# Shortening the start of the projection phase, the evacuation of the sample value columns and the last output store in the hybrid attention step kernel

A Trainium2 kernel in Tile, reviewed for correctness before it was run.

## The reference

~~~python
import jax
import jax.numpy as jnp
from jax import lax
import numpy as np
D_MODEL = 1024
BATCH = 1
SEQ = 1024
DEPTH = 1
DEC_BATCH = 1
DEC_SEQ = 64
PAST_LEN = 512
CHUNK = 64
LEFT_CHUNKS = 8
BAND = 512
N_HEADS_SB = 8
N_HEADS_CB = 8
HEAD_DIM = 64
WIDTH_SB = 512
WIDTH_CB = 512
REL_CLIP = 128
Q_BLOCK = 128
EPS = 1e-6
NEG_INF = -1e30
ATTN_SCALE = 0.125
IN_COLS = 6144
SPLIT_POINTS = (512, 1024, 1536, 2048, 2560, 3072, 3584, 4096, 5120)
kernel_name = "hybrid_stickbreak_chunkband_stream_step"
def rms_norm(x, w):
    xf = x.astype(jnp.float32)
    ms = jnp.mean(xf * xf, axis=-1, keepdims=True)
    return (xf * lax.rsqrt(ms + EPS)).astype(x.dtype) * w
def project(x, norm_w, w_in, q_norm_w, k_norm_w):
    h = rms_norm(x, norm_w) @ w_in
    sb_q, sb_k, sb_v, sb_z, cb_q, cb_k, cb_v, cb_z, g_sb, g_cb = jnp.split(h, SPLIT_POINTS, axis=-1)
    lead = x.shape[:-1]
    sb_q = sb_q.reshape(lead + (N_HEADS_SB, HEAD_DIM))
    sb_k = sb_k.reshape(lead + (N_HEADS_SB, HEAD_DIM))
    sb_v = sb_v.reshape(lead + (N_HEADS_SB, HEAD_DIM))
    cb_q = rms_norm(cb_q.reshape(lead + (N_HEADS_CB, HEAD_DIM)), q_norm_w)
    cb_k = rms_norm(cb_k.reshape(lead + (N_HEADS_CB, HEAD_DIM)), k_norm_w)
    cb_v = cb_v.reshape(lead + (N_HEADS_CB, HEAD_DIM))
    return sb_q, sb_k, sb_v, sb_z, cb_q, cb_k, cb_v, cb_z, g_sb, g_cb
def stick_breaking(q, k, v, q_pos, k_pos):
    z = jnp.einsum("bqhd,bkhd->bhqk", q, k).astype(jnp.float32) * ATTN_SCALE
    causal = k_pos[None, :] < q_pos[:, None]
    log_beta = jax.nn.log_sigmoid(z)
    log_keep = jnp.where(causal, jax.nn.log_sigmoid(-z), 0.0)
    suffix = lax.cumsum(log_keep, axis=3, reverse=True) - log_keep
    w = jnp.where(causal, jnp.exp(log_beta + suffix), 0.0)
    return jnp.einsum("bhqk,bkhd->bqhd", w.astype(v.dtype), v)
def band_attention(q, k, v, q_pos, k_pos, rel_bias):
    s = jnp.einsum("...qhd,...khd->...hqk", q, k).astype(jnp.float32) * ATTN_SCALE
    rel = jnp.clip(q_pos[..., :, None] - k_pos[..., None, :], -REL_CLIP, REL_CLIP) + REL_CLIP
    bias = jnp.moveaxis(rel_bias[:, rel], 0, -3).astype(jnp.float32)
    mask = (k_pos >= 0)[..., None, None, :]
    s = jnp.where(mask, s + bias, NEG_INF)
    p = jax.nn.softmax(s, axis=-1).astype(v.dtype)
    return jnp.einsum("...hqk,...khd->...qhd", p, v)
def chunk_band(kv, nc):
    b = kv.shape[0]
    kc = kv.reshape((b, nc, CHUNK) + kv.shape[2:])
    kp = jnp.pad(kc, ((0, 0), (LEFT_CHUNKS, 0), (0, 0), (0, 0), (0, 0)))
    return jnp.concatenate([kp[:, o:o + nc] for o in range(LEFT_CHUNKS + 1)], axis=2)
def merge(x, o_sb, z_sb, o_cb, z_cb, g_sb, g_cb, w_proj_sb, w_proj_cb, w_out):
    lead = x.shape[:-1]
    b_sb = (o_sb.reshape(lead + (WIDTH_SB,)) * jax.nn.silu(z_sb)) @ w_proj_sb
    b_cb = (o_cb.reshape(lead + (WIDTH_CB,)) * jax.nn.silu(z_cb)) @ w_proj_cb
    h = jax.nn.sigmoid(g_sb) * b_sb + jax.nn.sigmoid(g_cb) * b_cb
    return x + h @ w_out
def setup_inputs(seed: int = 0) -> dict:
    key = jax.random.key(seed)
    ks = jax.random.split(key, 14)
    f = jnp.float32
    r = min(BAND, PAST_LEN)
    def nrm(k, shape, scale):
        return jax.random.normal(k, shape, f) * scale
    return {
        "x_prompt": nrm(ks[0], (BATCH, SEQ, D_MODEL), 1.0),
        "x_sample": nrm(ks[1], (DEC_BATCH, DEC_SEQ, D_MODEL), 1.0),
        "cache_sb_k": nrm(ks[2], (DEPTH, DEC_BATCH, PAST_LEN, N_HEADS_SB, HEAD_DIM), 1.0),
        "cache_sb_v": nrm(ks[3], (DEPTH, DEC_BATCH, PAST_LEN, N_HEADS_SB, HEAD_DIM), 1.0),
        "cache_cb_k": nrm(ks[4], (DEPTH, DEC_BATCH, r, N_HEADS_CB, HEAD_DIM), 1.0),
        "cache_cb_v": nrm(ks[5], (DEPTH, DEC_BATCH, r, N_HEADS_CB, HEAD_DIM), 1.0),
        "norm_w": 1.0 + nrm(ks[6], (DEPTH, D_MODEL), 0.05),
        "w_in": nrm(ks[7], (DEPTH, D_MODEL, IN_COLS), D_MODEL ** -0.5),
        "q_norm_w": 1.0 + nrm(ks[8], (DEPTH, HEAD_DIM), 0.05),
        "k_norm_w": 1.0 + nrm(ks[9], (DEPTH, HEAD_DIM), 0.05),
        "rel_bias": nrm(ks[10], (DEPTH, N_HEADS_CB, 2 * REL_CLIP + 1), 0.5),
        "w_proj_sb": nrm(ks[11], (DEPTH, WIDTH_SB, D_MODEL), WIDTH_SB ** -0.5),
        "w_proj_cb": nrm(ks[12], (DEPTH, WIDTH_CB, D_MODEL), WIDTH_CB ** -0.5),
        "w_out": nrm(ks[13], (DEPTH, D_MODEL, D_MODEL), D_MODEL ** -0.5),
    }
def reference(x_prompt, x_sample, cache_sb_k, cache_sb_v, cache_cb_k, cache_cb_v,
              norm_w, w_in, q_norm_w, k_norm_w, rel_bias, w_proj_sb, w_proj_cb, w_out):
    b, t, _ = x_prompt.shape
    tn = x_sample.shape[1]
    p = cache_sb_k.shape[2]
    r = cache_cb_k.shape[2]
    nc = t // CHUNK
    nb = t // Q_BLOCK
    keep = min(BAND, t)
    pos_p = jnp.arange(t)
    qpos_blocks = pos_p.reshape(nb, Q_BLOCK)
    cb_qpos = pos_p.reshape(nc, CHUNK)
    cb_kpos = (jnp.arange(nc)[:, None] - LEFT_CHUNKS) * CHUNK + jnp.arange((LEFT_CHUNKS + 1) * CHUNK)[None, :]
    sb_s_kpos = jnp.arange(p + tn)
    s_qpos = p + jnp.arange(tn)
    cb_s_kpos = p - r + jnp.arange(r + tn)
    y_p, y_s = x_prompt, x_sample
    sb_k_p, sb_v_p, cb_k_p, cb_v_p = [], [], [], []
    sb_k_s, sb_v_s, cb_k_s, cb_v_s = [], [], [], []
    for l in range(DEPTH):
        sq, sk, sv, sz, cq, ck, cv, cz, gs, gc = project(y_p, norm_w[l], w_in[l], q_norm_w[l], k_norm_w[l])
        qb = jnp.moveaxis(sq.reshape(b, nb, Q_BLOCK, N_HEADS_SB, HEAD_DIM), 1, 0)
        o_sb = lax.map(lambda a: stick_breaking(a[0], sk, sv, a[1], pos_p), (qb, qpos_blocks))
        o_sb = jnp.moveaxis(o_sb, 0, 1).reshape(b, t, N_HEADS_SB, HEAD_DIM)
        o_cb = band_attention(cq.reshape(b, nc, CHUNK, N_HEADS_CB, HEAD_DIM),
                              chunk_band(ck, nc), chunk_band(cv, nc),
                              cb_qpos, cb_kpos, rel_bias[l])
        o_cb = o_cb.reshape(b, t, N_HEADS_CB, HEAD_DIM)
        y_p_next = merge(y_p, o_sb, sz, o_cb, cz, gs, gc, w_proj_sb[l], w_proj_cb[l], w_out[l])
        sb_k_p.append(sk)
        sb_v_p.append(sv)
        cb_k_p.append(ck[:, t - keep:])
        cb_v_p.append(cv[:, t - keep:])
        sq2, sk2, sv2, sz2, cq2, ck2, cv2, cz2, gs2, gc2 = project(y_s, norm_w[l], w_in[l], q_norm_w[l], k_norm_w[l])
        k_all = jnp.concatenate([cache_sb_k[l].astype(sk2.dtype), sk2], axis=1)
        v_all = jnp.concatenate([cache_sb_v[l].astype(sv2.dtype), sv2], axis=1)
        o_sb2 = stick_breaking(sq2, k_all, v_all, s_qpos, sb_s_kpos)
        kb = jnp.concatenate([cache_cb_k[l].astype(ck2.dtype), ck2], axis=1)
        vb = jnp.concatenate([cache_cb_v[l].astype(cv2.dtype), cv2], axis=1)
        o_cb2 = band_attention(cq2, kb, vb, s_qpos, cb_s_kpos, rel_bias[l])
        y_s_next = merge(y_s, o_sb2, sz2, o_cb2, cz2, gs2, gc2, w_proj_sb[l], w_proj_cb[l], w_out[l])
        sb_k_s.append(sk2)
        sb_v_s.append(sv2)
        cb_k_s.append(ck2)
        cb_v_s.append(cv2)
        y_p, y_s = y_p_next, y_s_next
    return (y_p, y_s,
            jnp.stack(sb_k_p), jnp.stack(sb_v_p), jnp.stack(cb_k_p), jnp.stack(cb_v_p),
            jnp.stack(sb_k_s), jnp.stack(sb_v_s), jnp.stack(cb_k_s), jnp.stack(cb_v_s))
_drawn_inputs = setup_inputs
def setup_inputs(seed=0):
    import zlib
    import numpy as np
    out = dict(_drawn_inputs(seed))
    spreads = {}
    factors = {'cache_sb_k': 4.589, 'cache_cb_k': 3.275, 'q_norm_w': 8.0, 'rel_bias': 4.11}
    for name, (base, spread) in spreads.items():
        noise = np.random.default_rng([zlib.crc32(name.encode()), seed]).standard_normal(out[name].shape)
        drawn = base * np.exp(spread * noise) if base else spread * noise
        out[name] = jnp.asarray(drawn.astype(out[name].dtype))
    for name, factor in factors.items():
        out[name] = (out[name] * factor).astype(out[name].dtype)
    return out
~~~

## The kernel before

This version passed the check below.

Parts that the change does not touch are left out, as marked.

~~~python
from contextlib import ExitStack
import concourse.bass as bass
import concourse.tile as tile
from concourse import mybir
from concourse._compat import with_exitstack
from concourse.masks import make_identity
F32 = mybir.dt.float32
F32R = mybir.dt.float32r
AF = mybir.ActivationFunctionType
OP = mybir.AluOpType
AX = mybir.AxisListType
PS = bass.MemoryType.PSUM
DR = bass.MemoryType.DRAM
D = 1024
KT = 8
NP = 1024
NS = 64
T = NP + NS
NT = 9
PAST = 512
NPAIR = 4
EPS = 1e-6
BIG = 1e30
CH = [(0, 384), (384, 768), (768, 1088)]
HF = T // 2
XC = [(0, 256), (256, HF)]
@with_exitstack
def hybrid_step_kernel(ctx: ExitStack, tc: tile.TileContext, x_prompt, x_sample, c_sbk, c_sbv, c_cbk, c_cbv,
                       norm_w, w_in, q_norm_w, k_norm_w, rel_bias, w_proj_sb, w_proj_cb, w_out,
                       y_p, y_s, o_sbk_p, o_sbv_p, o_cbk_p, o_cbv_p, o_sbk_s, o_sbv_s, o_cbk_s, o_cbv_s):
    nc = tc.nc
    V, A, G, TE, SP = nc.vector, nc.scalar, nc.gpsimd, nc.tensor, nc.sync
# ... lines 33 to 37 left out
    o_sbk_p, o_sbv_p, o_cbk_p, o_cbv_p, o_sbk_s, o_sbv_s, o_cbk_s, o_cbv_s = (
        a[0, 0].rearrange("t h d -> t (h d)")
        for a in (o_sbk_p, o_sbv_p, o_cbk_p, o_cbv_p, o_sbk_s, o_sbv_s, o_cbk_s, o_cbv_s))
    y_p, y_s = y_p[0], y_s[0]
    def rdma(out, in_):
        out, in_ = (a if isinstance(a, bass.AP) else a[:] for a in (out, in_))
# ... lines 44 to 57 left out
    dram = ctx.enter_context(tc.tile_pool(name="dram", bufs=1, space=DR))
    d_sbv = dram.tile([T, 512], F32, name="d_sbv")
    d_dv = dram.tile([T + PAST, 512], F32, name="d_dv")
    d_cbv = dram.tile([T, 512], F32, name="d_cbv")
    d_qT = {b: [dram.tile([128, 2, T], F32R, name=f"d_q{b}T{p}") for p in range(NPAIR)] for b in ("sb", "cb")}
    d_kT = {b: [dram.tile([128, 2, T], F32R, name=f"d_k{b}T{p}") for p in range(NPAIR)] for b in ("sb", "cb")}
    d_cT = {b: [dram.tile([128, 2, PAST], F32R, name=f"d_c{b}T{p}") for p in range(NPAIR)] for b in ("sb", "cb")}
    d_z = {b: [dram.tile([128, T], F32, name=f"d_z{b}{p}") for p in range(NPAIR)] for b in ("sb", "cb")}
    d_g = {b: [dram.tile([128, T], F32, name=f"d_g{b}{u}") for u in range(KT)] for b in ("sb", "cb")}
    d_o = {b: [[dram.tile([128, w], F32, name=f"d_o{b}{p}{h}") for h, w in enumerate((768, T - 768))]
               for p in range(NPAIR)] for b in ("sb", "cb")}
    d_rb = [dram.tile([128, 768], F32, name=f"d_rb{h}") for h in range(8)]
    consts = ctx.enter_context(tc.tile_pool(name="consts", bufs=1))
    def pad(pool, n):
        pool.tile([128, n // 4], F32, name=f"pad{n}", bufs=1)
    pad(consts, 96)
    ident = consts.tile([128, 128], F32, name="ident")
    make_identity(nc, ident)
    pad(consts, 64)
    wpool = ctx.enter_context(tc.tile_pool(name="wp", bufs=2))
    class Weights:
        def __init__(self):
            self.src, self.raw, self.sp = {}, {}, {}
        def load(self, key, pool, src, shape, extra="", nx=1):
            raw = pool.tile(shape, F32, name="wraw" + extra, bufs=nx if extra else 2)
            SP.dma_start(raw, src)
            self.raw[key] = (raw, pool, shape, extra)
        def hi(self, key):
            raw, pool, shape, extra = self.raw[key]
            h = pool.tile(shape, F32R, name="whi" + extra, bufs=2)
            A.activation(h, raw, AF.Copy)
            self.sp[key] = (h, None)
        def lo(self, key, eng=None):
            raw, pool, shape, extra = self.raw.pop(key)
            h = self.sp[key][0]
            l = pool.tile(shape, F32R, name="wlo" + extra, bufs=2)
            (eng or G).tensor_tensor(out=l, in0=raw, in1=h[:].bitcast(F32), op=OP.subtract)
            self.sp[key] = (h, l)
        def split(self, key, eng=None):
            self.hi(key)
            self.lo(key, eng)
    W = Weights()
    def load_unit(j):
        c = units[j][1]
        W.load(("u", j), wpool, w_in[:, c:c + 128].rearrange("(k p) n -> p k n", p=128), [128, KT, 128])
    xpool = ctx.enter_context(tc.tile_pool(name="xn", bufs=1, side="right"))
    x0 = xpool.tile([128, 4, T], F32R, name="xa")
    xm = xpool.tile([128, 2, 4, T], F32R, name="xm")
    x3 = xpool.tile([128, 4, T], F32R, name="xb")
# ... lines 107 to 115 left out
    pairs += [("copy", 5120 + 128 * j, d_g["cb"][j:j + 2]) for j in range(0, 4, 2)]
    units = [("ev_act", 5120 + 128 * j, (AF.Copy, d_g["cb"][j])) for j in range(4, KT)]
    def put_t(dst, src):
        A.activation(dst[0], src, AF.Copy)
        V.tensor_tensor(out=dst[1], in0=src, in1=dst[0].bitcast(F32), op=OP.subtract)
    def make_t(tm, pool):
        x = lambda s, h, k, c: xhl[s][h][:, k, c * HF:(c + 1) * HF].bitcast(F32)
        def put(n, k, src):
            put_t([tm[n][s][:, k] for s in range(2)], src)
        def sub(a, b, k):
            d = pool.tile([128, HF], F32, name="d")
            V.tensor_tensor(out=d, in0=x(0, *a[:1], k, a[1]), in1=x(0, *b[:1], k, b[1]), op=OP.subtract)
            V.tensor_tensor(out=d, in0=d, in1=x(1, *a[:1], k, a[1]), op=OP.add)
            V.tensor_tensor(out=d, in0=d, in1=x(1, *b[:1], k, b[1]), op=OP.subtract)
            return d
        def less(h, c, d, k):
            e = pool.tile([128, HF], F32, name="d")
            V.tensor_tensor(out=e, in0=x(0, h, k, c), in1=d, op=OP.subtract)
            V.tensor_tensor(out=e, in0=e, in1=x(1, h, k, c), op=OP.add)
            return e
        def sums_of(k):
# ... lines 137 to 150 left out
    psF = ctx.enter_context(tc.tile_pool(name="af", bufs=2, space=PS))
    with ExitStack() as ph:
        sx = ExitStack()
        natx = sx.enter_context(tc.tile_pool(name="natx", bufs=2))
        pn = ph.enter_context(tc.tile_pool(name="pn", bufs=2, side="right"))
        p1x = ExitStack()
        p1 = p1x.enter_context(tc.tile_pool(name="p1", bufs=2))
        psA = ph.enter_context(tc.tile_pool(name="p1acc", bufs=1, space=PS))
        psT = ph.enter_context(tc.tile_pool(name="p1tr", bufs=2, space=PS))
        psK = ph.enter_context(tc.tile_pool(name="p1k", bufs=1, space=PS))
        TO = [8] + list(range(8))
        NB = [1024, 2560, 2816, 2048, 2304, 1280, 3072, 3328]
        nb = len(NB)
        xts, xns, hl, cks = {}, {}, {}, {}
        def load_x(t):
            xt = p1.tile([128, D], F32, name="xt", bufs=4)
            SP.dma_start(xt[:rows(t)], tok(x_prompt, x_sample, t))
            xts[t] = xt
        def load_nat(i, h):
            W.load((i, h), wpool if h == 0 else natx,
# ... lines 171 to 173 left out
        nw8 = pn.tile([8, 128], F32, name="nw8", bufs=1)
# ... lines 175 to 180 left out
        half = pn.tile([128, 8], F32, name="half", bufs=1)
        G.memset(half, -0.5)
        wqk = pn.tile([128, 2, 64], F32, name="wqk", bufs=1)
        rbs = {}
        def load_rb():
            rbs[0] = p1.tile([128, 8, 257], F32, name="ck", bufs=1)
            SP.dma_start(rbs[0], rel_bias[0:1].to_broadcast([128, 8, 257]))
        def make_rb(h):
            rb = rbs[0]
            rx = p1.tile([128, 768], F32, name="rx", bufs=3)
            V.tensor_scalar(rx[:, 0:512], rb[:, h, 256:257].to_broadcast([128, 512]), -1.0, None, op0=OP.mult)
            V.tensor_scalar(rx[:, 512:768], rb[:, h, 255::-1], -1.0, None, op0=OP.mult)
            SP.dma_start(d_rb[h], rx)
        def rsqrt(dst, src, scale, n):
            G.tensor_scalar(dst, src, scale, EPS, op0=OP.mult, op1=OP.add)
            G.tensor_tensor(out=dst, in0=dst, in1=half[:src.shape[0], :n], op=OP.pow)
        rst = {}
        def prep_s(t):
            r = rows(t)
            sq = p1.tile([128, D], F32, name="sq", bufs=1)
            ms = p1.tile([128, 1], F32, name="ms", bufs=4)
            rst[t] = p1.tile([128, 1], F32, name="rs", bufs=4)
            A.activation(sq[:r], xts[t][:r], AF.Square, accum_out=ms[:r])
            rsqrt(rst[t][:r], ms[:r], 1.0 / D, 1)
        def prep_a(t):
            r = rows(t)
            xt = xts.pop(t)
            xn = p1.tile([128, D], F32, name="xn", bufs=2)
            for c in (slice(0, 512), slice(512, D)):
                V.scalar_tensor_tensor(xn[:r, c], xt[:r, c], rst[t][:r], nw[:r, c], op0=OP.mult, op1=OP.mult)
            xns[t] = xn
        xs = pn.tile([128, KT, 128], F32R, name="xs", bufs=1)
        def prep_b(t):
            r = rows(t)
            xn = xns.pop(t)
            for hf in range(2):
                pt = psT.tile([128, 4, 128], F32, name="pt")
                for k in range(4):
                    TE.transpose(pt[:, k, :r], xn[:r, (hf * 4 + k) * 128:(hf * 4 + k + 1) * 128], ident[:r, :r])
                if t == 8:
                    s = xs[:, hf * 4:hf * 4 + 4]
                    A.activation(s[:, :, 0:64], pt[:, :, :r], AF.Copy)
                    V.tensor_tensor(out=s[:, :, 64:128], in0=pt[:, :, :r], in1=s[:, :, 0:64].bitcast(F32),
                                    op=OP.subtract)
                    continue
                h, l = (xhl[s][hf][:, :, xc(t):xc(t) + r] for s in range(2))
                A.activation(h, pt[:, :, :r], AF.Copy)
                V.tensor_tensor(out=l, in0=pt[:, :, :r], in1=h.bitcast(F32), op=OP.subtract)
        def fold(pool, ps):
            n = ps.shape[-1]
            lo = pool.tile([64, 256], F32, name="fl", bufs=1)
            A.activation(lo[:, :n], ps[64:128], AF.Copy)
            V.tensor_tensor(out=lo[:, :n], in0=ps[0:64], in1=lo[:, :n], op=OP.add)
            return lo
        def evac_nat(i, t, ps):
            r = rows(t)
            if t == 8:
                ps = fold(pn, ps)
            c0 = NB[i]
            grp = c0 // 512
            n0 = c0 % 512
            if grp in (2, 6):
                v = pn.tile([128, 256], F32, name="vst", bufs=3)
                A.activation(v[:r], ps[:r, :], AF.Copy)
                dst = d_sbv if grp == 2 else d_cbv
                SP.dma_start(dst[t * 128:t * 128 + r, n0:n0 + 256], v[:r])
                if grp == 2:
# ... lines 248 to 253 left out
            sq = p1.tile([128, 256], F32, name="sqn")
            ms = p1.tile([128, 4], F32, name="msn")
            rs = p1.tile([128, 4], F32, name="rsn", bufs=3)
            qn = p1.tile([128, 4, 64], F32, name="qn", bufs=5)
            A.activation(qn[:r].rearrange("p h d -> p (h d)"), ps[:r, :], AF.Copy)
            A.activation(sq[:r], ps[:r, :], AF.Square)
            V.tensor_reduce(ms[:r], sq[:r].rearrange("p (h d) -> p h d", d=64), axis=AX.X, op=OP.add)
            rsqrt(rs[:r], ms[:r], 1.0 / 64, 4)
            return qn, rs
        def norm_nat(i, t, qn, rs):
            r = rows(t)
            n0 = NB[i] % 512
            isk = 1 if NB[i] // 512 == 5 else 0
            V.tensor_tensor(out=qn[:r], in0=qn[:r], in1=rs[:r, :, None].to_broadcast([r, 4, 64]), op=OP.mult)
            V.tensor_tensor(out=qn[:r], in0=qn[:r], in1=wqk[:r, None, isk, :].to_broadcast([r, 4, 64]),
                            op=OP.mult)
            if isk:
                if t == 8:
# ... lines 272 to 275 left out
        def post_nat(i, t, qn):
# ... lines 277 to 280 left out
            if t in (8, 4):
                hl[0] = p1.tile([128, 2, 2, 576], F32R, name="hl", bufs=3)
            h = hl[0]
            pt = psK.tile([128, 2, 128], F32, name="pk")
# ... lines 285 to 287 left out
            c = 512 if t == 8 else (t % 4) * 128
            o = slice(c, c + r)
            A.activation(h[:, :, 0, o], pt[:, :, :r], AF.Copy)
            V.tensor_tensor(out=h[:, :, 1, o], in0=pt[:, :, :r], in1=h[:, :, 0, o].bitcast(F32), op=OP.subtract)
            dst = (d_kT if isk else d_qT)["cb"]
# ... lines 293 to 297 left out
        def cache_load(b):
            src = c_sbk if b == "sb" else c_cbk
            ck = p1.tile([128, 4, 512], F32, name="ck", bufs=1)
            SP.dma_start(ck, src.rearrange("(t p) c -> p t c", p=128))
            cks[b] = ck
        def cache_pair(b, p):
            pt = psK.tile([128, 4, 128], F32, name="pc")
            for t in range(4):
                TE.transpose(pt[:, t], cks[b][:, t, p * 128:(p + 1) * 128], ident)
            h = p1.tile([128, 2, 512], F32R, name="hc", bufs=1)
            A.activation(h[:, 0], pt[:].rearrange("p t c -> p (t c)"), AF.Copy)
            V.tensor_tensor(out=h[:, 1], in0=pt[:].rearrange("p t c -> p (t c)"), in1=h[:, 0].bitcast(F32),
                            op=OP.subtract)
            rdma(d_cT[b][p], h)
        raws, blk, sums = {}, {}, {}
        def load_raw(n):
# ... lines 314 to 320 left out
            raws[n] = (natx if own else wpool).tile([128, 4, 256], F32, name="wrawx" if own else "wraw",
                                                    bufs=1 if own else 2)
            SP.dma_start(raws[n], w_in[h * 512:(h + 1) * 512, c:c + 256].rearrange("(k p) n -> p k n", p=128))
        def presum(n):
            i, s = divmod(n, 7)
            if i >= len(pairs) or s not in (1, 4, 6):
                return
            a, b = slice(0, 128), slice(128, 256)
            r1, r2 = raws[2 * i], raws[2 * i + 1]
            def total(x, y, op):
                d = ws.tile([128, 4, 128], F32, name="ws")
                V.tensor_tensor(out=d, in0=x, in1=y, op=op)
                return d[:]
            if s == 1:
                sums[1] = total(r1[:, :, b], r2[:, :, b], OP.add)
                sums[2] = total(sums[1], r1[:, :, a], OP.subtract)
            elif s == 4:
# ... lines 338 to 341 left out
        def prep(n):
            i, s = divmod(n, 7)
            if i >= len(pairs):
                return
            a, b = slice(0, 128), slice(128, 256)
            r1, r2 = raws[2 * i], raws[2 * i + 1] if s else None
            if s == 0:
# ... lines 349 to 356 left out
            if s in (2, 3, 4):
                t = natx.tile(shape, F32R, name="wlox" if s == 3 else "whix", bufs=2)
            else:
                t = wpool.tile(shape, F32R, name="whi" if s in (0, 5) else "wlo", bufs=2)
            A.activation(t[:, 0], src, AF.Copy)
            G.tensor_tensor(out=t[:, 1], in0=src, in1=t[:, 0].bitcast(F32), op=OP.subtract)
            blk[n] = t
# ... lines 364 to 366 left out
        idle = psK.tile([128, 4, 128], F32, name="pc")
# ... lines 368 to 371 left out
        nwt = pn.tile([128, 8], F32, name="nwt", bufs=1)
        spread = [psF.tile([128, 512], F32, name="acc") for c in range(2)]
# ... lines 374 to 376 left out
        nw = p1.tile([128, D], F32, name="nw", bufs=1)
        for c in range(2):
            for k in range(4):
                TE.transpose(spread[c][:, k * 128:(k + 1) * 128],
                             nwt[:, 4 * c + k:4 * c + k + 1].to_broadcast([128, 128]), ident)
            V.tensor_copy(nw[:, c * 512:(c + 1) * 512], spread[c])
        beat(5)
        prep_s(8)
        prep_a(8)
        prep_s(0)
        prep_b(8)
        beat(3)
        prep_a(0)
        W.hi((0, 0))
        W.hi((0, 1))
        W.lo((0, 0), V)
        W.lo((0, 1), V)
        load_x(4)
        pend, raw1 = [], None
        def ready(j):
            if 2 < j < 7:
                prep_a(j + 1)
            prep_b(j)
            if j == 0:
                prep_s(1)
            if j < 3:
                prep_a(j + 1)
            if j + 2 < 8:
                prep_s(j + 2)
# ... lines 406 to 411 left out
        for i in range(nb):
            for ti, t in enumerate(TO):
                r = rows(t)
                last = (i, ti) >= (nb - 1, NT - 3)
                ps = (psA if ti % 3 == 2 and not last else psF).tile([128, 512], F32, name="acc")[:, :256]
                ns = 2 if t == 8 else 3
                steps = [(k, n) for k in range(KT) for n in range(ns)]
                if i == 0:
                    steps.sort(key=lambda e: (e[1], e[0]))
                    if ti == 0:
                        part8, steps = steps[12:], steps[:12]
# ... lines 423 to 429 left out
                if i == 0 and ti == 0:
                    ps8 = ps
                    continue
                if i == 0 and ti == 1:
                    evac_nat(0, 8, ps8)
                if len(pend) >= 3 or (pend and pend[0][0] < i and ti > 3):
                    post_nat(*pend.pop(0))
                got = evac_nat(i, t, ps)
                if raw1:
# ... lines 439 to 459 left out
                if i >= 5 and p1x is not None and not pend and not raw1 and ti >= 3:
                    p1x.close()
                    p1x = None
                    tp = sx.enter_context(tc.tile_pool(name="tp", bufs=1))
                    pad(tp, 64)
                    tms = [[tp.tile([128, 4, HF], F32R, name=f"t{n}{s}") for s in "hl"] for n in range(4)]
                    ws = sx.enter_context(tc.tile_pool(name="ws", bufs=3))
                    tq = ph.enter_context(tc.tile_pool(name="tq", bufs=3))
# ... lines 468 to 493 left out
                if (i, ti) == (1, 0):
                    V.tensor_scalar(wqk[:, 0], wqk[:, 0], -0.125, None, op0=OP.mult)
        for _ in tjobs:
            pass
    with ExitStack() as ph:
        up = ph.enter_context(tc.tile_pool(name="a2u", bufs=3, side="right"))
        psB = ph.enter_context(tc.tile_pool(name="a2p", bufs=1, space=PS))
        LEAD, HB = 5, 4
# ... lines 502 to 504 left out
        def step():
            for e in later[:]:
                e[0] -= 1
                if e[0] < 0:
                    later.remove(e)
                    e[1]()
        def stores(pair, half, c, src, dst):
            a, b = XC[c]
            for o, n0, n in pieces(half * HF + a, half * HF + b):
                pair(dst[..., n0:n0 + n], src[..., o:o + n])
        def emit(i, w, half, c, src, ps):
            kind, _, arg = pairs[i]
            n = XC[c][1] - XC[c][0]
            plain = lambda d, s: SP.dma_start(d, s)
            if kind in ("sig", "silu", "copy"):
                sg = up.tile([128, 2, 288], F32R, name="hl", bufs=HB)[:, 0].bitcast(F32)
                A.activation(sg[:, :n], src[:, :n], AF.Copy if kind == "copy" else AF.Sigmoid)
                if kind == "silu":
                    V.tensor_tensor(out=sg[:, :n], in0=sg[:, :n], in1=src[:, :n], op=OP.mult)
                soon(0, lambda: stores(plain, half, c, sg[:, :n], arg[w][:]))
                return
            h = up.tile([128, 2, 288], F32R, name="hl", bufs=HB)
            A.activation(h[:, 0, :n], src[:, :n], AF.Copy)
            V.tensor_tensor(out=h[:, 1, :n], in0=src[:, :n], in1=h[:, 0, :n].bitcast(F32), op=OP.subtract)
            p = arg + w
            dst = (d_kT if kind == "k" else d_qT)["sb"][p]
            soon(0, lambda: stores(rdma, half, c, h[:, :, :n], dst[:]))
            if kind == "q":
                return
            kf = src
            if ps:
                kf = up.tile([128, 288], F32, name="kf", bufs=2)
                V.tensor_copy(kf[:, :n], src[:, :n])
            def out():
                pt = psF.tile([128, 512], F32, name="acc")
                ko = up.tile([128, 2, 128], F32, name="ko", bufs=4)
                cols = slice(p * 128, (p + 1) * 128)
                for t in range(2):
                    TE.transpose(pt[:, t * 128:(t + 1) * 128], kf[:, t * 128:(t + 1) * 128], ident)
                if c == 1:
                    TE.transpose(pt[:32, 256:384], kf[:, 256:288], ident)
                    kos = up.tile([32, 128], F32, name="kos", bufs=2)
                    A.activation(kos, pt[:32, 256:384], AF.Copy)
                    SP.dma_start(o_sbk_s[32 * half:32 * half + 32, cols], kos)
                A.activation(ko[:, :2], pt[:, :256].rearrange("p (t c) -> p t c", c=128), AF.Copy)
                a = half * 512 + c * 256
                SP.dma_start(o_sbk_p[a:a + 256, cols].rearrange("(t q) c -> q t c", q=128), ko[:, :2])
            soon(2 if (w, half) == (0, 1) else 1, out)
        dvs = []
        def dv_load(r0, rows_, cur, prev, c):
            a, b = (up.tile([128, 256], F32, name=x, bufs=3) for x in ("dva", "dvb"))
# ... lines 556 to 565 left out
        def dv_sub():
            r0, r, c, a, b = dvs.pop(0)
            G.tensor_tensor(out=a[:r], in0=a[:r], in1=b[:r], op=OP.subtract)
            soon(0, lambda: SP.dma_start(d_dv[r0:r0 + r, c], a[:r]))
        dv_jobs = []
        for c in (slice(0, 256), slice(256, 512)):
            for r0, src, n in ((0, d_sbv, 8), (NP, c_sbv, 4)):
                for t in range(n):
# ... lines 574 to 589 left out
        BANK = "1231223"
        for i in range(len(pairs)):
            bank, s1, u2, u3 = {}, {}, {}, {}
            for s in range(7):
# ... lines 594 to 604 left out
                for c, (a, b) in enumerate(XC):
                    m = b - a
                    if s < 3:
                        bank[BANK[s], c] = psB.tile([128, 512], F32, name=f"b{BANK[s]}{c}")
# ... lines 609 to 613 left out
                    if s == 0:
                        s1[c] = up.tile([128, 288], F32, name="s1")
                        A.activation(s1[c][:, :m], ps[:, :m], AF.Copy)
                    elif s in (1, 4):
                        u = up.tile([128, 288], F32, name="u2" if s == 1 else "u3")
# ... lines 619 to 637 left out
    ak = att.enter_context(tc.tile_pool(name="ak", bufs=2))
    pad(ak, 64)
    am = att.enter_context(tc.tile_pool(name="am", bufs=2))
    pad(am, 64)
    psZ = att.enter_context(tc.tile_pool(name="az", bufs=3, space=PS))
    psT = att.enter_context(tc.tile_pool(name="at", bufs=2, space=PS))
    psO = att.enter_context(tc.tile_pool(name="ao", bufs=1, space=PS))
    ab = att.enter_context(tc.tile_pool(name="ab", bufs=1))
    sbx = ExitStack()
    ax = sbx.enter_context(tc.tile_pool(name="axs", bufs=2))
    imp = ax.tile([128, NP], F32, name="imp", bufs=1)
    G.memset(imp[:, 0:896], 0.0)
    V.tensor_tensor_scan(imp[:, 896:1024], ident, ident, 0.0, op0=OP.max, op1=OP.max)
    ims = ax.tile([128, 576], F32, name="ims", bufs=1)
# ... lines 652 to 654 left out
    vl = ax.tile([128, NPAIR, 16], F32, name="vl", bufs=1)
    vrow = ax.tile([16, 512], F32, name="vrow", bufs=1)
# ... lines 657 to 659 left out
    def make_vl():
        pt = psT.tile([128, 4, 128], F32, name="pt")
# ... lines 662 to 688 left out
    sqs = am.tile([128, 2, 128], F32R, name="sqs", bufs=1)
    G.memset(sqs[:].bitcast(F32), 0.0)
    def alloc_q(key, ci):
        if ci == 3:
            SQ[key, 3] = sqs
        else:
            n = min(CH[ci][1], NP) - CH[ci][0]
            SQ[key, ci] = am.tile([128, 4, n], F32R, name=f"sq{ci}", bufs=2 if ci == 2 else 1)
        return SQ[key, ci]
    def alloc_k(key, s):
        if s:
            KS[key, 1] = ak.tile([128, 2, 576], F32R, name="kss", bufs=1)
        else:
            KS[key, 0] = ak.tile([128, 2, NP], F32R, name="ks", bufs=2)
        return KS[key, s]
    def load_v(b, p):
        src, cache, n0 = (d_dv, d_dv[NP:NP + PAST], NP + PAST) if b == "sb" else (d_cbv, c_cbv, NP)
        c = slice(p * 128, (p + 1) * 128)
        vp = am.tile([128, 8, 128], F32, name="vp", bufs=2)
        vs = am.tile([128, 5, 128], F32, name="vs", bufs=1)
# ... lines 709 to 724 left out
    def ev_act(func, dst, ci, a, b, ps):
        n = b - a
        sg = am.tile([128, 384], F32, name="sg", bufs=3)
# ... lines 728 to 730 left out
    KIND = {"ev_act": ev_act}
# ... lines 732 to 747 left out
    def run_fill():
        for j, (kind, c, args) in enumerate(units):
            wh, wl = W.sp.pop(("u", j))
            for ci, (a, b) in enumerate(CH):
                ps = psF.tile([128, 512], F32, name="acc")
                for k in range(KT):
                    for n, (w, x) in enumerate(((wh, 0), (wh, 1), (wl, 0))):
                        TE.matmul(ps[:, :b - a], w[:, k], xk(x, k)[:, a:b], start=k == 0 and n == 0,
                                  stop=k == KT - 1 and n == 2)
                        if ci == k == n == 0 and j + 1 == len(units):
                            load_og("sb", 0, late["y"])
                            late["tbx"] = ExitStack()
                            late["tbp"] = late["tbx"].enter_context(tc.tile_pool(name="tbp", bufs=1, side="right"))
# ... lines 761 to 776 left out
        late["tbt"] = xpool.tile([128, KT, T], F32, name="xm")
# ... lines 778 to 785 left out
    def load_proj(i):
        if i < 8:
# ... lines 788 to 792 left out
            raw = wpool.tile([128, 4, 256], F32, name="wraw")
# ... lines 794 to 798 left out
    def load_og(b, ci, stage, ps=range(NPAIR)):
        a, e = CH[ci]
        for p in ps:
            if b == "sb":
                ots[ci, p] = stage.tile([128, 384], F32, name="ot", bufs=4)
            elif p % 2 == 0:
                t = stage.tile([128, 2, 384], F32, name="ot", bufs=2)
# ... lines 806 to 821 left out
    def load_gate(pool, name, key, us, ci):
        a, e = CH[ci]
        gts[key] = pool.tile([128, 2, 384], F32, name=name, bufs=2)
        for w, d in enumerate(us):
            SP.dma_start(gts[key][:, w, :e - a], d[:, a:e])
    def proj_sb(pool):
# ... lines 828 to 831 left out
        for j, (i, ci) in enumerate(order):
# ... lines 833 to 839 left out
            for uu in range(2):
                cw = slice(uu * 128, uu * 128 + 128)
                ps = psF.tile([128, 512], F32, name="acc")
# ... lines 843 to 865 left out
    def proj_cb(j):
# ... lines 867 to 878 left out
        if ci:
            ps = late["psB"].tile([128, 2, 512], F32, name=f"b{ci + 1}")
            pp = [ps[:, uu] for uu in range(2)]
        else:
            pp = [late["psA"].tile([128, 512], F32, name=f"b1{uu}") for uu in range(2)]
# ... lines 884 to 912 left out
    def sums_h(k):
        f, tk = late["tbt"], late["tk"][k]
        x = lambda h, c: f[:, k + 4 * h, 512 * c:512 * c + 512]
        d = [psF.tile([128, 512], F32, name="acc")[:] for _ in range(2)]
# ... lines 917 to 957 left out
    def qk(i):
# ... lines 959 to 963 left out
        be = am.tile([128, NP], F32, name="be", bufs=5)
# ... lines 965 to 968 left out
        if b == "cb":
            kp = am.tile([128, 4], F32, name="sm", bufs=6)
            bt = BI[2 * p + hd] if t < 8 else BI["s", p]
            off = 0 if t == 8 else 640 - n
        for j, (x, y) in enumerate(hs):
            z = psZ.tile([128, 512], F32, name="z")
# ... lines 975 to 1005 left out
    def tr(i):
# ... lines 1007 to 1017 left out
        for g, kbs in groups.items():
            wk = (b, p, j, hd, g)
            if wk not in wT:
                wT[wk] = ak.tile([128, 4, 256], F32, name="wT", bufs=6)
            w = wT[wk]
            pt = psT.tile([128, 4, 128], F32, name="pt")
# ... lines 1024 to 1038 left out
    def load_z(b, p, j):
        zt = ak.tile([128, 256], F32, name="zt", bufs=4)
# ... lines 1041 to 1043 left out
    def av(b, p, j):
        o = psO.tile([128, 256], F32, name="o")
# ... lines 1046 to 1097 left out
    def load_bias(h):
        bt = ab.tile([128, 640], F32, name="bias", bufs=4)
# ... lines 1100 to 1104 left out
        if h % 2:
            bs = BI["s", h // 2] = ab.tile([128, 576], F32, name="bsm", bufs=1)
# ... lines 1107 to 1118 left out
    FP = 180
# ... lines 1120 to 1129 left out
    LAG = 4
    avq = []
    for i in range(len(seq) + LAG + 2):
        m = 0
        if i < len(seq):
            b, p, t, hd = seq[i]
            if b == "cb" and p == 0 and t == 8 and hd == 0:
                sbx.close()
                yst = ExitStack()
                late["y"] = yst.enter_context(tc.tile_pool(name="ay", bufs=2))
# ... lines 1140 to 1175 left out
    hp = ctx.enter_context(tc.tile_pool(name="hp", bufs=1))
    wslot = lambda n, dt=F32: hp.tile([128, 4, 256], dt, name=f"wo{n}")
# ... lines 1178 to 1180 left out
    tk = late["tk"] = [hp.tile([128, 2, 4, 512], F32R, name=f"tk{k}") for k in range(3)]
    late["h"] = {0: [hp.tile([128, 4, 512], F32R, name=f"h0{s}") for s in "hl"]}
    m4 = ExitStack()
    gp = m4.enter_context(tc.tile_pool(name="ogc", bufs=1))
    late["og"] = [gp.tile([128, NPAIR, T], F32R, name=f"og{s}") for s in range(2)]
    late["y"] = m4.enter_context(tc.tile_pool(name="p4", bufs=2))
# ... lines 1187 to 1190 left out
    def load_ow(n, pool, name, bufs=None):
        oraw[n] = pool.tile([128, 4, 256], F32, name=name, bufs=bufs)
# ... lines 1193 to 1199 left out
    OP_ = [0, 3, 2, 1, 4, "b", 5, 6]
    def prep_o(n, eng=G):
        i, q = divmod(n, 8)
        if i > 1:
            return
        r = lambda k, w: oraw[i, k, w]
        s = OP_[q]
        def total(name, x, y, op):
            d = (late["ev"][1][:, 8:12] if name is None
                 else late["ow2"].tile([128, 4, 256], F32, name=name, bufs=1)[:])
# ... lines 1210 to 1213 left out
        elif s == 2:
            src = osum[2] = total("ws2", r(0, 1), r(1, 1), OP.add)
        elif s == 1:
            src = osum[1] = total("ws1", osum[2], r(0, 0), OP.subtract)
# ... lines 1218 to 1221 left out
        if q % 4 < 2:
            h, l = (wpool.tile([128, 4, 256], F32R, name=x, bufs=2) for x in ("whi", "wlo"))
        else:
            h, l = (wslot(x, F32R) for x in ((0, 1) if q % 4 == 2 else (3, 4)))
        A.activation(h, src, AF.Copy)
        eng.tensor_tensor(out=l, in0=src, in1=h[:].bitcast(F32), op=OP.subtract)
        oblk[n] = (h, l)
    late["o"] = prep_o
    for ci in range(3):
# ... lines 1231 to 1233 left out
        if ci == 2:
# ... lines 1235 to 1237 left out
            late["h"][1] = [xpool.tile([128, 4, T], F32R, name=f"x{s}") for s in "ab"]
# ... lines 1239 to 1244 left out
    psA = late["psA"] = ctx.enter_context(tc.tile_pool(name="o5", bufs=1, space=PS))
    late["psB"] = m4.enter_context(tc.tile_pool(name="p5", bufs=1, space=PS))
    tjobs = iter(())
    for j in range(12):
# ... lines 1249 to 1251 left out
        if j == 1:
            G.tensor_tensor(out=wsum[3], in0=wsum[0], in1=wsum[1], op=OP.add)
        if j == 2:
            G.tensor_tensor(out=wsum[2], in0=wsum[3], in1=wsum[2], op=OP.subtract)
# ... lines 1256 to 1270 left out
    psB = ctx.enter_context(tc.tile_pool(name="o6", bufs=1, space=PS))
    ow1 = late["ow"] = ctx.enter_context(tc.tile_pool(name="ow1", bufs=2))
    s1 = [ow1.tile([128, 2, 256], F32, name="s1", bufs=2) for _ in range(2)]
    hs = ow1.tile([128, KT, 128], F32R, name="hs", bufs=1)
    load_ow((0, 0, 1), ow1, "qraw", 2)
    load_ow((0, 1, 1), ow1, "qraw", 2)
    ow = late["ow2"] = ctx.enter_context(tc.tile_pool(name="ow2", bufs=2))
    slots = [ow.tile([128, 2, 256], F32, name="xr", bufs=2) for _ in range(2)]
    osum[1] = wsum[2][:]
    tk.append(ow1.tile([128, 2, 4, 512], F32R, name="tk3", bufs=1))
    def parts_hs():
        f = late["tbt"][:, :, NP:T]
        A.activation(hs[:, :, 0:64], f, AF.Copy)
        G.tensor_tensor(out=hs[:, :, 64:128], in0=f, in1=hs[:, :, 0:64].bitcast(F32), op=OP.subtract)
    def last_sums():
# ... lines 1286 to 1295 left out
        late["ev"] = xpool.tile([128, 34, 256], F32, name="xm")
        late["ev"] = [late["ev"][:, 17 * j:17 * j + 17] for j in range(2)]
    xrs = {}
    def load_r(i, w, half, c=0, eng=A):
        cs = slice(512 * i + 256 * w, 512 * i + 256 * w + 256)
        if half is None:
            xrs[i, w, None, 0] = ow.tile([64, 256], F32, name="xs", bufs=1)
            eng.dma_start(xrs[i, w, None, 0], x_sample[:, cs])
            return
        xr = xrs[i, w, half, c] = slots.pop(0)
        slots.append(xr)
        a = 512 * half + 256 * c
        eng.dma_start(xr, x_prompt[a:a + 256, cs].rearrange("(t q) n -> q t n", q=128))
    def store_y(i, w, half, c, y):
        cs = slice(512 * i + 256 * w, 512 * i + 256 * w + 256)
        a = 512 * half + 256 * c
        A.dma_start(y_p[a:a + 256, cs].rearrange("(t q) n -> q t n", q=128), y)
    h0, h1 = late["h"][0], late["h"][1]
    left = {0: lambda s, k: h0[s][:, k], 1: lambda s, k: tk[k][:, s, 3], 2: lambda s, k: tk[k][:, s, 0],
            3: lambda s, k: h1[s][:, k, 0:512], 4: lambda s, k: tk[k][:, s, 1], 5: lambda s, k: tk[k][:, s, 2],
            6: lambda s, k: h1[s][:, k, 512:1024]}
    OB = {0: 1, 1: 2, 2: 3, 3: 1, 4: 2, 5: 2, 6: 3}
    for c in range(2):
# ... lines 1319 to 1324 left out
    for i in range(2):
# ... lines 1326 to 1328 left out
        for q, s in enumerate(OP_):
# ... lines 1330 to 1332 left out
            if i == 0:
# ... lines 1334 to 1338 left out
                elif q == 6:
                    load_ow((1, 1, 1), ow1, "qraw", 2)
            wh, wl = oblk.pop(n)
            if n == 0:
                first = wh, wl
            for c in range(2) if s != "b" else ():
                if s < 3:
                    bank[OB[s], c] = (psB if s else psA).tile([128, 2, 256], F32, name=f"b{OB[s]}{c}")
                ps = bank[OB[s], c]
                for t in range(2):
                    ts_ = slice((2 * c + t) * 128, (2 * c + t) * 128 + 128)
                    for k in range(4):
                        for e, (xs_, wt_) in enumerate(((0, wh), (1, wh), (0, wl))):
# ... lines 1352 to 1354 left out
                if s == 0:
                    A.activation(s1[c], p, AF.Copy)
                    if n == 0 and c == 0:
                        next(tjobs)
# ... lines 1359 to 1364 left out
                elif s == 1:
                    V.tensor_tensor(out=u2[c], in0=p, in1=s1[c], op=OP.add)
                elif s == 4:
                    V.tensor_tensor(out=u3[c], in0=p, in1=s1[c], op=OP.add)
                    V.tensor_tensor(out=u3[c], in0=bank[3, c][:], in1=u3[c], op=OP.add)
                if s in (3, 4, 5, 6):
                    w, half = {3: (0, 0), 4: (1, 1), 5: (1, 0), 6: (0, 1)}[s]
                    ys.append(ys.pop(0))
                    y = ys[-1]
                    x = {3: xrs.pop((i, w, half, c)) if s == 3 else None, 4: None, 5: s1[c], 6: u2[c]}[s]
                    if s == 4:
                        p, x = u3[c], xrs.pop((i, 1, 1, c))
                    V.tensor_tensor(out=y, in0=p, in1=x, op=OP.add)
                    store_y(i, w, half, c, y)
            for s_, wh, wl in ([] if n == 0 else [(0,) + first, (3, wh, wl)] if n == 1 else
                               [(s, wh, wl)] if s in (0, 3, "b", 5) else []):
                w = 0 if s_ in (0, 3) else 1
                r = 0 if s_ in (0, "b") else 1
                if r == 0:
                    sam[w] = (psB.tile([128, 2, 256], F32, name="b20")[:, 0] if n < 2
                              else psF.tile([128, 512], F32, name="acc")[:, :256])
# ... lines 1386 to 1389 left out
                if r == 1:
                    cs = slice(512 * i + 256 * w, 512 * i + 256 * w + 256)
                    lo = ow.tile([64, 256], F32, name="fl", bufs=1)
                    A.activation(lo, sam[w][64:128], AF.Copy)
                    V.tensor_tensor(out=lo, in0=sam[w][0:64], in1=lo, op=OP.add)
                    V.tensor_tensor(out=lo, in0=lo, in1=xrs.pop((i, w, None, 0)), op=OP.add)
                    A.dma_start(y_s[:, cs], lo)
            if s == "b":
                for c in range(2):
                    for w, half, x in ((1, 0, s1), (0, 1, u2)):
                        V.tensor_tensor(out=x[c], in0=x[c], in1=xrs.pop((i, w, half, c)), op=OP.add)
                continue
            for nxt in {3: ((i, 1, 1),), 1: ((i, 1, 0),), 2: ((i, 0, 1),), 5: ((1, 0, 0),) if i == 0 else ()}.get(s, ()):
                for c in range(2):
# ... lines 1404 to 1408 left out
_INS = ['x_prompt', 'x_sample', 'cache_sb_k', 'cache_sb_v', 'cache_cb_k', 'cache_cb_v', 'norm_w', 'w_in',
        'q_norm_w', 'k_norm_w', 'rel_bias', 'w_proj_sb', 'w_proj_cb', 'w_out']
_OUTS = [(1, 1024, 1024), (1, 64, 1024),
         (1, 1, 1024, 8, 64), (1, 1, 1024, 8, 64), (1, 1, 512, 8, 64), (1, 1, 512, 8, 64),
         (1, 1, 64, 8, 64), (1, 1, 64, 8, 64), (1, 1, 64, 8, 64), (1, 1, 64, 8, 64)]
def kernel(**inputs):
# ... lines 1415 to 1420 left out
    for name in _INS:
        a = _np.ascontiguousarray(inputs[name])
        arrays[f"in_{name}_dram"] = a
        args.append(nc.dram_tensor(f"in_{name}_dram", a.shape, mybir.dt.from_np(a.dtype),
                                   kind="ExternalInput").ap())
    for i, shape in enumerate(_OUTS):
        args.append(nc.dram_tensor(f"out_{i}_dram", shape, F32, kind="ExternalOutput").ap())
# ... lines 1428 to 1432 left out
~~~

## The change

The change trims latency at both ends of the kernel. At the start, the rounding of the first weight block and the normalisation of prompt tile 0 are cut into pieces, so that the first matmuls can begin sooner and VectorE fills a wait inside `prep_b(8)`. For the sample rows, the folded value tile goes straight to DRAM without a second copy. At the end, the last result tile is added and stored in two halves from two DMA queues, so that the first store overlaps the second add.

~~~diff
--- before.py
+++ after.py
@@ -81,12 +81,14 @@
         def load(self, key, pool, src, shape, extra="", nx=1):
             raw = pool.tile(shape, F32, name="wraw" + extra, bufs=nx if extra else 2)
             SP.dma_start(raw, src)
             self.raw[key] = (raw, pool, shape, extra)
-        def hi(self, key):
+        def hi(self, key, cuts=1):
             raw, pool, shape, extra = self.raw[key]
             h = pool.tile(shape, F32R, name="whi" + extra, bufs=2)
-            A.activation(h, raw, AF.Copy)
+            for j in range(cuts):
+                k = slice(4 // cuts * j, 4 // cuts * (j + 1))
+                A.activation(h[:, k], raw[:, k], AF.Copy)
             self.sp[key] = (h, None)
         def lo(self, key, eng=None):
             raw, pool, shape, extra = self.raw.pop(key)
             h = self.sp[key][0]
@@ -201,17 +203,19 @@
             ms = p1.tile([128, 1], F32, name="ms", bufs=4)
             rst[t] = p1.tile([128, 1], F32, name="rs", bufs=4)
             A.activation(sq[:r], xts[t][:r], AF.Square, accum_out=ms[:r])
             rsqrt(rst[t][:r], ms[:r], 1.0 / D, 1)
-        def prep_a(t):
+        def prep_a(t, halves=(0, 1)):
             r = rows(t)
-            xt = xts.pop(t)
-            xn = p1.tile([128, D], F32, name="xn", bufs=2)
-            for c in (slice(0, 512), slice(512, D)):
-                V.scalar_tensor_tensor(xn[:r, c], xt[:r, c], rst[t][:r], nw[:r, c], op0=OP.mult, op1=OP.mult)
-            xns[t] = xn
+            if t not in xns:
+                xns[t] = p1.tile([128, D], F32, name="xn", bufs=2)
+            for hf in halves:
+                c = slice(512 * hf, 512 * hf + 512)
+                V.scalar_tensor_tensor(xns[t][:r, c], xts[t][:r, c], rst[t][:r], nw[:r, c], op0=OP.mult, op1=OP.mult)
+            if halves[-1] == 1:
+                del xts[t]
         xs = pn.tile([128, KT, 128], F32R, name="xs", bufs=1)
-        def prep_b(t):
+        def prep_b(t, between=None):
             r = rows(t)
             xn = xns.pop(t)
             for hf in range(2):
                 pt = psT.tile([128, 4, 128], F32, name="pt")
@@ -219,8 +223,10 @@
                     TE.transpose(pt[:, k, :r], xn[:r, (hf * 4 + k) * 128:(hf * 4 + k + 1) * 128], ident[:r, :r])
                 if t == 8:
                     s = xs[:, hf * 4:hf * 4 + 4]
                     A.activation(s[:, :, 0:64], pt[:, :, :r], AF.Copy)
+                    if hf:
+                        between()
                     V.tensor_tensor(out=s[:, :, 64:128], in0=pt[:, :, :r], in1=s[:, :, 0:64].bitcast(F32),
                                     op=OP.subtract)
                     continue
                 h, l = (xhl[s][hf][:, :, xc(t):xc(t) + r] for s in range(2))
@@ -239,10 +245,11 @@
             c0 = NB[i]
             grp = c0 // 512
             n0 = c0 % 512
             if grp in (2, 6):
-                v = pn.tile([128, 256], F32, name="vst", bufs=3)
-                A.activation(v[:r], ps[:r, :], AF.Copy)
+                v = ps if t == 8 else pn.tile([128, 256], F32, name="vst", bufs=3)
+                if t < 8:
+                    A.activation(v, ps, AF.Copy)
                 dst = d_sbv if grp == 2 else d_cbv
                 SP.dma_start(dst[t * 128:t * 128 + r, n0:n0 + 256], v[:r])
                 if grp == 2:
                     SP.dma_start(tok(o_sbv_p, o_sbv_s, t)[:, n0:n0 + 256], v[:r])
@@ -383,12 +390,12 @@
         beat(5)
         prep_s(8)
         prep_a(8)
         prep_s(0)
-        prep_b(8)
+        prep_b(8, lambda: prep_a(0, (0,)))
         beat(3)
-        prep_a(0)
-        W.hi((0, 0))
+        prep_a(0, (1,))
+        W.hi((0, 0), 2)
         W.hi((0, 1))
         W.lo((0, 0), V)
         W.lo((0, 1), V)
         load_x(4)
@@ -1373,8 +1380,15 @@
                     y = ys[-1]
                     x = {3: xrs.pop((i, w, half, c)) if s == 3 else None, 4: None, 5: s1[c], 6: u2[c]}[s]
                     if s == 4:
                         p, x = u3[c], xrs.pop((i, 1, 1, c))
+                    if (i, s, c) == (1, 6, 1):
+                        a = 512 * half + 256 * c
+                        for t, eng in ((0, A), (1, SP)):
+                            V.tensor_tensor(out=y[:, t], in0=p[:, t], in1=x[:, t], op=OP.add)
+                            eng.dma_start(y_p[a + 128 * t:a + 128 * t + 128,
+                                              512 * i + 256 * w:512 * i + 256 * w + 256], y[:, t])
+                        continue
                     V.tensor_tensor(out=y, in0=p, in1=x, op=OP.add)
                     store_y(i, w, half, c, y)
             for s_, wh, wl in ([] if n == 0 else [(0,) + first, (3, wh, wl)] if n == 1 else
                                [(s, wh, wl)] if s in (0, 3, "b", 5) else []):
~~~

## The check

The check is the build for the chip, then a run in the instruction-level simulator with its race detector on. The run must end, and the outputs must be finite and agree with the reference within bounds. The ways it can end:

A. it passes
B. a data race: two accesses to the same memory (SBUF, PSUM or DRAM) that nothing orders, a PSUM bank conflict among them
C. a semaphore race: a wait that different increments can meet, or an increment or clear that is not ordered with a wait and can change what the wait sees
D. deadlock or hang: instructions wait on each other for ever, whether the build finds the cycle, the simulator stops, or the run times out
E. NaN or inf turns up in an output or on the way
F. wrong values: finite, but they differ from the reference by more than the check allows
G. a read of memory that was never written or still holds another tile's data, or an access out of bounds
H. the build refuses the kernel: no space, an operand or instruction that the hardware rules do not allow, or a check of the builder such as low-precision accumulation
I. the chip stops the program with an error

## The review, before the run

**1. `Weights.hi`, shared by weight blocks of more than one shape.** This is the riskiest edit, because a general helper now contains a literal extent. The old body wrote the whole tile with `A.activation(h, raw, AF.Copy)`. The new one loops over `k = slice(4 // cuts * j, 4 // cuts * (j + 1))` on dim 1.
- `cuts=2` writes 0:2 and 2:4, and `cuts=1` writes 0:4. Both cover a `[128, 4, 256]` block, the evident shape of the `(i, h)` keys.
- `load_unit` loads another shape through the same class: `W.load(("u", j), wpool, ..., [128, KT, 128])`, with `KT = 8`. The default `cuts=1` gives `slice(0, 4)`, so k-tiles 4 to 7 of `h` are not written.
- In bytes per partition, the tile is 8·128·4 = 4096, of which 2048 are written and 2048 are not.

The readers cover the full tile. `lo` does `tensor_tensor(out=l, in0=raw, in1=h[:].bitcast(F32), ...)` over all eight k-tiles. `run_fill` then takes `wh, wl = W.sp.pop(("u", j))` and multiplies `w[:, k]` for `k in range(KT)`.

`units` is not empty: it holds four `ev_act` entries, `j in range(4, KT)`. The visible code fills `W.sp` only in `hi` and `lo`, and `split` calls `self.hi(key)` with the default. The call for the units is in left-out lines, but no other visible route produces a `("u", j)` entry.

The `whi` tag in `wpool` has two slots, used many times before by the natural blocks and by `prep`. The unwritten half therefore still belongs to an earlier tile. Tile's semaphores do not help, since no write of those bytes exists to wait for. The simulator should refuse the read, first in `lo` of a unit, before wrong gate values could reach `y_p`.

**2. `evac_nat` at `t == 8`.** `v = ps` looks like a DMA from PSUM, which the Trainium skill's page "PSUM — Partial Sum Buffer" rules out. However, `ps = fold(pn, ps)` has already rebound the name to the SBUF tile `fl`, `[64, 256]`, and r = 64. Both halves of the fold finish before the stores. `fl` has one buffer, so the next fold waits for the DMAs; this costs time but forms no cycle. For `t < 8`, r = 128, so dropping `[:r]` changes nothing. Safe.

**3. `prep_a` in halves.** `prep_a(0, (0,))` allocates `xns[0]` and keeps `xts[0]`. `prep_a(0, (1,))` writes the other 512 columns and deletes `xts[0]`. Other calls do both halves and delete. `xn` has two buffers, for tiles 8 and 0. `prep_s(0)` has already made `rst[0]`, and `nw` is written earlier. Both halves precede `prep_b(0)`. Safe.

**4. `between()` in `prep_b`.** It runs only for `t == 8`, `hf == 1`, and that call passes a lambda. The delayed subtract still reads the live `pt` and the `s[:, :, 0:64]` written by ScalarE. It only moves later on VectorE. Safe.

**5. Last store.** At `(1, 6, 1)`, `w, half = (0, 1)` and a = 512 + 256 = 768. The halves go to rows 768–895 and 896–1023. This matches `(t q) n -> q t n`, where t selects blocks of 128 rows. The DRAM rows and the `y[:, t]` slices are disjoint, so the A and SP queues need no mutual order. Each store depends on its own add. `continue` is on the last `c` and skips only the whole-tile add and store. Safe.

**6. Numerics and semaphores.** Splitting the activation, the scaling and the last add leaves each element's arithmetic unchanged. No manual semaphores are added, and no new PSUM tile appears.

Least trust: the literal `4` in `hi`, against the `[128, KT, 128]` unit tiles.

Chances: A 8%, B 1%, C 1%, D 2%, E 3%, F 4%, G 78%, H 2%, I 1%.

Forecast: G.

## The result

The version read memory that it had not written, or went out of bounds.

~~~text
RuntimeError: Attempt to read data for sbuf tensor whi_7079 (id: 796) accessed memory that's potentially conflicting with
  - whi_6774 (line 367, id: 768)
~~~

## The repair

A later version passed the same check. Against the failing version:

~~~diff
--- before.py
+++ after.py
@@ -80,19 +80,19 @@
             self.src, self.raw, self.sp = {}, {}, {}
         def load(self, key, pool, src, shape, extra="", nx=1):
             raw = pool.tile(shape, F32, name="wraw" + extra, bufs=nx if extra else 2)
             SP.dma_start(raw, src)
             self.raw[key] = (raw, pool, shape, extra)
         def hi(self, key, cuts=1):
             raw, pool, shape, extra = self.raw[key]
             h = pool.tile(shape, F32R, name="whi" + extra, bufs=2)
             for j in range(cuts):
-                k = slice(4 // cuts * j, 4 // cuts * (j + 1))
+                k = slice(shape[1] // cuts * j, shape[1] // cuts * (j + 1))
                 A.activation(h[:, k], raw[:, k], AF.Copy)
             self.sp[key] = (h, None)
         def lo(self, key, eng=None):
             raw, pool, shape, extra = self.raw.pop(key)
             h = self.sp[key][0]
             l = pool.tile(shape, F32R, name="wlo" + extra, bufs=2)
             (eng or G).tensor_tensor(out=l, in0=raw, in1=h[:].bitcast(F32), op=OP.subtract)
             self.sp[key] = (h, l)
         def split(self, key, eng=None):
~~~

## Why

**The fault.** The rewritten `Weights.hi` puts a fixed extent into a helper that serves tiles of more than one shape:

`k = slice(4 // cuts * j, 4 // cuts * (j + 1))`

The version before wrote the whole tile with `A.activation(h, raw, AF.Copy)`. With the default `cuts=1` the new loop runs once and writes only `h[:, 0:4]`. That is all of a tile with four k-tiles. `load_unit` loads `[128, KT, 128]` with `KT = 8`, so k-tiles 4 to 7 of `h` get no write: 4·128·4 = 2048 of the 4096 bytes per partition.

**How the message arises.** `whi` in `wpool` has two slots. `prep` uses them for the pair blocks and the units use them later.

The message names the earlier owner as `whi_6774 (line 367, ...)`. Up to that point the hunks of the change add seven lines, so line 367 of the failing file is line 360 of the version before. Counted from the left-out markers, that is `t = wpool.tile(shape, F32R, name="whi" if s in (0, 5) else "wlo", bufs=2)` in `prep`. The slot last held one of `prep`'s blocks.

A unit's tile then takes the slot at its first write, which covers only the lower half. The upper half still belongs to `prep`'s tile. In code order the first full read is in `lo`, `in1=h[:].bitcast(F32)`. Later `run_fill` reads `w[:, k]` for all eight k. The simulator refuses either of these reads, since the bytes belong to an earlier tile. No semaphore was missing, because the needed write did not exist.

**The repair.** The one changed line is

`k = slice(shape[1] // cuts * j, shape[1] // cuts * (j + 1))`

A unit now gets `slice(0, 8)`, the whole tile again. A block with four k-tiles and `cuts=2` still gets 0:2 and 2:4. The bytes that were missed are now written with the right values, so this cures the fault and does not merely quiet the checker. It holds only while `cuts` divides `shape[1]`, as it does in the calls printed.

The repair touches nothing else. The split `prep_a`, `between`, the direct store of the folded tile and the halved last store therefore stayed as they were, and the version containing them passed.

**What is not settled.** The message gives neither the reading instruction nor the key, so `lo` and the unit number are inferred. The calls that process the units are left out. A unit tile is the only printed case with more than four k-tiles that goes through this helper.

## On a chip

A chip has no such owner check, so going by the code alone it would use the stale bytes of `prep`'s tile in k-tiles 4 to 7 of `wh`. Because `lo` computes `raw - h` from the same stale bytes, `wh + wl` still comes near `raw`; what is lost is mainly the precision of the hi/lo split (a larger `l` rounded to F32R, and stale `wh` against the second part of x). The size of that error, and whether it would leave the bounds, is not run.

## The review in hindsight

The review was right in letter and cause. The deciding step was to take the literal `4` in `hi` to every caller of the class and not only to the two calls shown in the diff. `load_unit`'s `[128, KT, 128]` with `KT = 8` then left 2048 bytes unwritten. It closed the path by checking that `units` is not empty and that `lo` and `run_fill` read all eight k-tiles. It also named `prep` among the earlier users of the slots, which the line number in the message bears out.

One place is loose. "before wrong gate values could reach `y_p`" treats the stale half as plainly wrong weights. `lo` subtracts the same stale bytes, so most of the error cancels in `wh + wl`. This does not affect the forecast, since the read is refused first.

## What to carry to other kernels

When a whole-tile operation in a shared helper is cut into pieces, list every shape that reaches the helper and check that the pieces cover each one, default argument included. Derive the extent from the tile's shape and not from the one caller being tuned. In a pool whose slots rotate, an unwritten part of a reused slot still belongs to the earlier tile that wrote it, and ordering between instructions cannot make up for a write that does not exist.
